# A change to a kernel

A Trainium2 kernel in Tile. Each change is traced through the code before it is run; then its result is given, and at the end why.

## The inputs

From the reference program:

~~~python
D_MODEL = 1024
BATCH = 1
SEQ = 2048
DEPTH = 1
GRID_W = 64
CTX_LEN = 256
D_MIX = D_MODEL
RET_DIM = 64
RET_WIDTH = D_MIX // 2
RET_HEADS = RET_WIDTH // RET_DIM
RWKV_DIM = 64
RWKV_WIDTH = D_MIX - RET_WIDTH
RWKV_HEADS = RWKV_WIDTH // RWKV_DIM
DECAY_LORA = 64
ICLR_LORA = 64
GATE_LORA = 128
CHUNK = 128
CONV_W = 3
N_EXPERTS = 16
EC_CAPACITY = 2
D_EXPERT = D_MODEL
ROPE_BASE = 10000.0
NORM_EPS = 1e-6
RWKV_GN_EPS = 64e-5
RET_COLS = 5 * RET_WIDTH
RWKV_SPLITS = (RWKV_WIDTH, RWKV_WIDTH, RWKV_WIDTH, DECAY_LORA, DECAY_LORA, ICLR_LORA, GATE_LORA, GATE_LORA)
RWKV_COLS = sum(RWKV_SPLITS)
D_IN = RET_COLS + RWKV_COLS
kernel_name = 'hybrid_retention_rwkv7_ecmoe_dit_layer'
_drawn_inputs = setup_inputs
def setup_inputs(seed: int = 0) -> dict:
    key = jax.random.key(seed)
    ks = jax.random.split(key, 24)
    nrm = lambda k, shape, s: s * jax.random.normal(k, shape, jnp.float32)
    L, D, W, E, F = DEPTH, D_MODEL, RWKV_WIDTH, N_EXPERTS, D_EXPERT
    return {
        'x': nrm(ks[0], (BATCH, SEQ, D), 1.0),
        'c': nrm(ks[1], (BATCH, D), 1.0),
        'ctx': nrm(ks[2], (BATCH, CTX_LEN, D), 1.0),
        'c_ctx': nrm(ks[3], (D,), 1.0),
        'w_mod': nrm(ks[4], (L, D, 6 * D), 0.5 * D ** -0.5),
        'b_mod': nrm(ks[5], (L, 6 * D), 0.02),
        'norm_gains': 1.0 + nrm(ks[6], (L, 4, D), 0.1),
        'w_in': nrm(ks[7], (L, D, D_IN), D ** -0.5),
        'rwkv_conv': jnp.array([0.3, 1.0, 0.3], jnp.float32)[None, :, None] + nrm(ks[8], (L, CONV_W, RWKV_COLS), 0.05),
        'rwkv_w0': jnp.linspace(-6.0, -1.0, W, dtype=jnp.float32) + nrm(ks[9], (L, 2, W), 0.1),
        'rwkv_w2': nrm(ks[10], (L, 2, DECAY_LORA, W), 0.5 * DECAY_LORA ** -0.5),
        'rwkv_a0': nrm(ks[11], (L, W), 0.1),
        'rwkv_a2': nrm(ks[12], (L, ICLR_LORA, W), 0.5 * ICLR_LORA ** -0.5),
        'rwkv_g2': nrm(ks[13], (L, 2, GATE_LORA, W), GATE_LORA ** -0.5),
        'rwkv_k_k': 0.85 + nrm(ks[14], (L, W), 0.05),
        'rwkv_k_a': 1.0 + nrm(ks[15], (L, W), 0.05),
        'rwkv_r_k': nrm(ks[16], (L, W), 0.1),
        'rwkv_lnx_w': 1.0 + nrm(ks[17], (L, W), 0.1),
        'rwkv_lnx_b': nrm(ks[18], (L, W), 0.02),
        'w_out': nrm(ks[19], (L, D_MIX, D), D_MIX ** -0.5),
        'w_router': nrm(ks[20], (L, D, E), D ** -0.5),
        'w_gate': nrm(ks[21], (L, E, D, F), D ** -0.5),
        'w_up': nrm(ks[22], (L, E, D, F), D ** -0.5),
        'w_down': nrm(ks[23], (L, E, F, D), F ** -0.5),
    }
def setup_inputs(seed=0):
    import zlib
    import numpy as np
    out = dict(_drawn_inputs(seed))
    spreads = {}
    factors = {'rwkv_lnx_b': 6.423}
    for name, (base, spread) in spreads.items():
        noise = np.random.default_rng([zlib.crc32(name.encode()), seed]).standard_normal(out[name].shape)
        drawn = base * np.exp(spread * noise) if base else spread * noise
        out[name] = __import__('jax').numpy.asarray(drawn.astype(out[name].dtype))
    for name, factor in factors.items():
        out[name] = (out[name] * factor).astype(out[name].dtype)
    return out
~~~

## The kernel

This version passes the check below. Parts that the changes do not touch are left out, as marked.

~~~python
from contextlib import ExitStack
import numpy as np
import concourse.bass as bass
import concourse.tile as tile
from concourse import mybir
from concourse._compat import with_exitstack
F32 = mybir.dt.float32
F32R = mybir.dt.float32r
BF16 = mybir.dt.bfloat16
I32 = mybir.dt.int32
AF = mybir.ActivationFunctionType
OP = mybir.AluOpType
AX = mybir.AxisListType
PSUM = bass.MemoryType.PSUM
D = 1024
# ... lines 16 to 68 left out
def body(ctx: ExitStack, tc, a, out, scratch, stop=None, only=None):
# ... lines 70 to 99 left out
    def columns_phase():
        with ExitStack() as es:
# ... lines 102 to 104 left out
            u.wp = es.enter_context(tc.tile_pool(name="uw", bufs=2))
# ... lines 106 to 126 left out
            raw = pool.tile([128, 128], F32, name="praw")
            nc.vector.memset(raw, 0.0)
            def rows(r0, src, n):
                nc.gpsimd.dma_start(out=raw[r0:r0 + n, :], in_=src.rearrange("o (n c) -> (o n) c", c=128))
# ... lines 131 to 133 left out
            for t in range(3):
                rows(P_CONV + 16 * t, cv[t:t + 1, 0:1664], 13)
                nc.gpsimd.dma_start(out=raw[P_CONV + 16 * t + 13:P_CONV + 16 * t + 14, 0:64], in_=cv[t:t + 1, 1664:1728])
# ... lines 137 to 142 left out
            def normed(src, n, rows):
# ... lines 144 to 146 left out
                junk = one.tile([128, D], BF16, name="hjunk")
                ss = one.tile([128, 1], F32, name="hss", bufs=4)
                nc.scalar.activation(junk[:n], xt[:n], AF.Square, accum_out=ss[:n])
# ... lines 150 to 158 left out
            def modulated(src, k, s, hi, lo, m):
                h = one.tile([128, 512], F32, name="hh", bufs=2)
                nc.scalar.activation(h[:, :m], src, AF.Identity, scale=s1[:, k, s:s + 1], bias=sh1[:, k, s:s + 1])
# ... lines 162 to 177 left out
            def tiles_of(s, t0, m):
                src = ctx_d if s else x_d
                return [normed(src, 128, [(0, src[t0 + j:t0 + j + 128, :])]) for j in range(0, m, 128)]
# ... lines 181 to 238 left out
            nc.tensor.transpose(pr[:, 0:128], raw, ident)
# ... lines 240 to 297 left out
    def u_cols(u, hi, lo, pieces, between):
# ... lines 299 to 303 left out
        def weights(*cols):
            h = wp.tile([128, KT, 256], F32R, name="whi")
            l = wp.tile([128, KT, 256], F32R, name="wlo")
            n = sum(m for _, m in cols)
            for k in range(0, KT, 2):
                raw = wp.tile([128, 2, 256], F32, name="wraw", bufs=2)
                o = 0
                for c, m in cols:
                    nc.sync.dma_start(out=raw[:, :, o:o + m], in_=wv[:, k:k + 2, c:c + m])
                    o += m
                nc.scalar.copy(out=h[:, k:k + 2, :n], in_=raw[:, :, :n])
                nc.vector.tensor_sub(l[:, k:k + 2, :n], raw[:, :, :n], h[:, k:k + 2, :n].bitcast(F32))
# ... lines 316 to 346 left out
        for pi, (s, t0, n, _) in enumerate(pieces):
# ... lines 348 to 368 left out
        for pi, (s, t0, n, _) in enumerate(pieces):
# ... lines 370 to 387 left out
        for bi in range(0, 12, 2):
# ... lines 389 to 391 left out
            for j in range(2):
# ... lines 393 to 396 left out
                for pi, (s, t0, n, _) in enumerate(pieces):
# ... lines 398 to 458 left out
    def in_order(op):
        return lambda *args, **kw: tc.keep_in_program_order(op(*args, **kw))
    mm, turn = in_order(nc.tensor.matmul), in_order(nc.tensor.transpose)
    SLOTS = 14
    RAWS = 3
    class Ordered:
        def __init__(self, engine):
            self.engine = engine
        def __getattr__(self, name):
            return in_order(getattr(self.engine, name))
    vec, act = Ordered(nc.vector), Ordered(nc.scalar)
    def rwkv():
        with ExitStack() as es:
# ... lines 472 to 495 left out
            class Job:
# ... lines 497 to 500 left out
                def loads(self):
                    d, col = self.d, self.col
                    def load(src, x):
                        nc.sync.dma_start(out=x.rearrange("p (h t) -> p h t", h=4),
                                          in_=src[:, :, col:col + NB].rearrange("h p t -> p h t"))
                        return x
                    self.cum = load((g.sf, g.sb)[d], one.tile([128, 1024], F32, name="cum"))
                    self.ar = one.tile([128, 2, 1024], F32, name="ar", bufs=3)
                    load(g.nkk, self.ar[:, 0])
                    if not self.ctx:
                        load(g.r, self.ar[:, 1])
                def loads_b(self):
                    col = self.col
                    self.bk = one.tile([128, 8, 4, C], F32, name="bk")
                    for z in range(2):
                        for src, o in ((g.b, 3 * z), (g.km, 1 + z)):
                            for m in range(2):
                                t0 = col + 128 * m + 64 * z
                                nc.sync.dma_start(out=self.bk[:, m:8:2, o, :],
                                                  in_=src[:, :, t0:t0 + C].rearrange("h p t -> p h t"))
# ... lines 521 to 550 left out
                def product(self, m, q):
# ... lines 552 to 555 left out
                    ps = [pps.tile([128, 4, 128], F32, name="pA", bufs=2) for _ in range(2)]
# ... lines 557 to 565 left out
                def corners(self, q):
                    d, xp = self.d, self.e[:, 0:512].rearrange("p (t j) -> p t j", j=32)
                    for b2 in range(2):
                        r0 = 64 * q + 32 * b2
                        src = self.ab[r0:r0 + 32, q].rearrange("p m h (y z t) -> p t y z (m h)", y=2, z=2)[:, :, b2]
                        vec.transpose(out=xp[r0:r0 + 32].rearrange("p t j -> p (t j)"), in_=self.rev(src))
# ... lines 572 to 611 left out
                    self.at = one.tile([128, 2, 4, 128], F32, name="at")
# ... lines 613 to 768 left out
            for _ in chain:
                fill(F_END)
            for _ in columns:
# ... lines 772 to 774 left out
    def ret_columns(es, stage):
        wp = es.enter_context(tc.tile_pool(name="rw", bufs=KT))
# ... lines 777 to 809 left out
        def raw_weights(j, k, raw):
            nc.sync.dma_start(out=raw, in_=wv[:, k, W * j:W * j + W])
            return raw
        def weights(raw):
            hi, lo = wp.tile([128, W], F32R, name="rwh"), wp.tile([128, W], F32R, name="rwl")
            act.copy(out=hi, in_=raw)
            vec.tensor_sub(lo, raw, hi.bitcast(F32))
# ... lines 817 to 875 left out
    late = ctx.enter_context(tc.tile_pool(name="late", bufs=1))
    logits = late.tile([128, NT, 16], F32, name="logits")
    def out_phase():
        with ExitStack() as es:
            one = es.enter_context(tc.tile_pool(name="o1", bufs=1))
            two = es.enter_context(tc.tile_pool(name="o2", bufs=2))
# ... lines 882 to 898 left out
            def weights():
                nc.scalar.dma_start(out=wr, in_=a["w_router"].rearrange("l (k p) e -> p (l k) e", p=128))
                wo = a["w_out"].rearrange("l (k p) n -> p (l k) n", p=128)
                for k in range(KT):
                    raw = one.tile([128, D], F32, name=("xt", "h2", "hT")[k % 3])
                    nc.scalar.dma_start(out=raw, in_=wo[:, k, :])
                    nc.scalar.copy(out=wh[:, k, :], in_=raw)
                    nc.vector.tensor_sub(wl[:, k, :], raw, wh[:, k, :].bitcast(F32))
                for i, (name, src) in enumerate((("gt", g.mod[0:1, :]), ("sh2", g.mod[1:2, :]), ("sc2", g.mod[2:3, :]))):
                    nc.scalar.dma_start(out=rows[name], in_=bcast(src, D))
# ... lines 909 to 935 left out
            class Chunk:
# ... lines 937 to 979 left out
                    py = pps.tile([128, 2, 512], F32, name="py", bufs=1)
# ... lines 981 to 1005 left out
                        ps = pps.tile([128, 4, 128], F32, name="pb", bufs=2)
                        for s in range(4):
                            turn(ps[:, s, :], self.lat[:, 512 * j + 128 * s:512 * j + 128 * s + 128], ident)
                        js = slice(4 * j, 4 * j + 4)
                        nc.scalar.copy(out=lh[:, js], in_=ps)
                        nc.vector.tensor_sub(ll[:, js], ps, lh[:, js].bitcast(F32))
                def mix(self, j):
                    if j == 0:
                        self.pm = pps.tile([128, 2, 512], F32, name="pm", bufs=1)
                    for k in range(KT):
                        for z, (x, w) in enumerate(((self.lh, wh), (self.lh, wl), (self.ll, wh))):
                            mm(self.pm[:, j, :], x[:, k, :], w[:, k, 512 * j:512 * j + 512],
                               start=(k == 0 and z == 0), stop=(k == KT - 1 and z == 2))
                def norms(self):
                    xt = one.tile([128, D], F32, name="xt")
                    nc.sync.dma_start(out=xt, in_=x_d[self.r, :])
                    pmf = self.pm.rearrange("p j n -> p (j n)")
                    junk = one.tile([128, D], BF16, name="junk")
                    self.t = t = one.tile([128, D], F32, name="h2")
                    ss = two.tile([128, 1], F32, name="s1_")
                    nc.scalar.activation(junk, pmf, AF.Square, accum_out=ss)
                    rstd(ss, 1.0 / D, eps1)
                    nc.vector.scalar_tensor_tensor(t, pmf, ss, rows["gt"], op0=OP.mult, op1=OP.mult)
                    nc.vector.tensor_add(xt, xt, t)
                    nc.scalar.dma_start(out=g.x1[self.r, :], in_=xt)
                    ss = two.tile([128, 1], F32, name="s2_")
                    nc.scalar.activation(junk, xt, AF.Square, accum_out=ss)
                    rstd(ss, 1.0 / D, eps1)
                    nc.vector.scalar_tensor_tensor(t, xt, ss, rows["sc2"], op0=OP.mult, op1=OP.mult)
                    nc.gpsimd.tensor_add(t, t, rows["sh2"])
                    nc.scalar.dma_start(out=g.h2[self.r, :], in_=t)
                def route(self):
                    hT = one.tile([128, KT, 128], F32, name="hT")
                    for j in range(2):
                        ps = pps.tile([128, 4, 128], F32, name="pb", bufs=2)
                        for s in range(4):
                            turn(ps[:, s, :], self.t[:, 512 * j + 128 * s:512 * j + 128 * s + 128], ident)
                        nc.scalar.copy(out=hT[:, 4 * j:4 * j + 4], in_=ps)
                    pl = pps.tile([128, 16], F32, name="pb", bufs=2)
                    for k in range(KT):
                        mm(pl, hT[:, k, :], wr[:, k, :], start=(k == 0), stop=(k == KT - 1))
                    nc.vector.tensor_copy(logits[:, self.i, :], pl)
            ch = [Chunk(i) for i in range(NT)]
            on = lambda i: 0 <= i < NT
            for i in range(-2, NT + 1):
                if on(i):
                    ch[i].split()
                if on(i + 2):
                    ch[i + 2].turns()
                if on(i + 1):
                    if i == -1:
                        nc.scalar.dma_start(out=lnw, in_=bcast(a["rwkv_lnx_w"], W))
                    ch[i + 1].loads()
                    ch[i + 1].outputs(0, Sf)
                if on(i + 2):
                    ch[i + 2].scores()
                if on(i + 1):
                    ch[i + 1].outputs(1, Sf)
                    ch[i + 1].gated()
                    if on(i + 2):
                        Sf = advance(Sf, i + 1)
                if on(i):
                    ch[i].mix(0)
                if on(i):
                    ch[i].mix(1)
                if on(i - 1):
                    ch[i - 1].route()
                if on(i):
                    ch[i].norms()
                if i == -2:
                    weights()
    if only != "m":
        out_phase()
    else:
        d_ = scratch("s_logits", [128, NT * 16])
        nc.sync.dma_start(out=logits.rearrange("p t e -> p (t e)"), in_=d_)
    if stop == "o":
        d_ = scratch("s_logits", [128, NT * 16])
        nc.sync.dma_start(out=d_, in_=logits.rearrange("p t e -> p (t e)"))
        return
    g.acc = scratch("s_acc", [T, D])
    E_ = 16
    CAP = 256
    LAST = 5
    def moe_phase():
        with ExitStack() as es:
            keep = es.enter_context(tc.tile_pool(name="mk", bufs=1))
            aux = keep.tile([128, E_, NT, 5], BF16, name="aux")
            pos = keep.tile([128, 2, 128], F32, name="pos")
            slots = keep.tile([128, CAP], BF16, name="slots")
            take = weights(es)
            first = [take(nc.gpsimd) for _ in range(5)]
            with tc.tile_pool(name="tk", bufs=1) as one, tc.tile_pool(name="tkp", bufs=1, space=PSUM) as pps:
                z = one.tile([128, D], F32, name="zero")
                nc.gpsimd.memset(z, 0.0)
                top = one.tile([128, 257], F32, name="top")
                nc.sync.dma_start(out=top, in_=a["c_top"])
                same, before, part = top[:, 0:128], top[:, 128:256], top[:, 256:257]
                ex = one.tile([128, NT, E_], F32, name="ex")
                red = one.tile([128, NT], F32, name="red")
                b16 = lambda x: x[:, :, None].to_broadcast([128, NT, E_])
                nc.vector.tensor_reduce(red, logits, axis=AX.X, op=OP.max)
                nc.vector.tensor_sub(ex, logits, b16(red))
                nc.scalar.activation(ex, ex, AF.Exp)
                nc.vector.tensor_reduce(red, ex, axis=AX.X, op=OP.add)
                nc.vector.reciprocal(red, red)
                nc.vector.tensor_mul(ex, ex, b16(red))
                row = one.tile([16, T], F32, name="row")
                for j in range(4):
                    ps = pps.tile([16, 4, 128], F32, name="pr", bufs=2)
                    for i in range(4):
                        nc.tensor.transpose(ps[:, i, :], ex[:, 4 * j + i, :], ident)
                    nc.scalar.copy(out=row[:, 512 * j:512 * j + 512], in_=ps.rearrange("p i t -> p (i t)"))
                G = one.tile([128, 256], F32, name="G")
                nc.sync.dma_start(out=G, in_=row.rearrange("p (s t) -> p s t", s=8))
                nc.sync.dma_start(out=g.acc.rearrange("(i p) d -> p i d", p=128),
                                  in_=z[:, None, :].to_broadcast([128, NT, D]))
                rest = one.tile([128, E_, NT], F32, name="rest")
                nc.vector.tensor_copy(rest, ex.rearrange("p t e -> p e t"))
                for j in range(3):
                    nc.vector.tensor_copy(aux[:, :, :, 2 + j], rest)
                    if j < 2:
                        nc.vector.tensor_sub(rest, rest, aux[:, :, :, 2 + j])
                nc.vector.tensor_copy(aux[:, :, :, 0], part[:, :, None].to_broadcast([128, E_, NT]))
                for i in range(NT):
                    nc.gpsimd.memset(aux[:, :, i, 1], float(i))
                nc.gpsimd.iota(slots, pattern=[[1, CAP]], base=1, channel_multiplier=0,
                               allow_small_or_imprecise_dtypes=True)
                thr = one.tile([128, 1], I32, name="thr")
                nc.vector.memset(thr, 0)
                junk = one.tile([128, 256], F32, name="tjunk")
                bits = one.tile([128, 3], I32, name="bits")
                for i in range(3):
                    nc.vector.memset(bits[:, i:i + 1], (i + 1) << 28)
                for bit in range(28, -1, -2):
                    tr = one.tile([128, 3], I32, name="trial", bufs=2)
                    nc.vector.tensor_tensor(tr, bits, thr.to_broadcast([128, 3]), op=OP.bitwise_or)
                    cnt = one.tile([128, 3], F32, name="cnt", bufs=2)
                    for i in range(3):
                        nc.vector.tensor_scalar(junk, G, tr[:, i:i + 1].bitcast(F32), 0.0, op0=OP.is_ge, op1=OP.add,
                                                accum_out=cnt[:, i:i + 1])
                    ps = pps.tile([128, 3], F32, name="pc", bufs=2)
                    nc.tensor.matmul(ps, same, cnt, start=True, stop=True)
                    if bit:
                        nc.vector.tensor_scalar(bits, bits, 2, None, op0=OP.logical_shift_right)
                    ok = one.tile([128, 3], I32, name="ok", bufs=2)
                    nc.vector.tensor_scalar(ok, ps, float(CAP), None, op0=OP.is_ge)
                    for i in range(3):
                        nc.vector.copy_predicated(thr, ok[:, i:i + 1], tr[:, i:i + 1])
                th = thr.bitcast(F32)
                gt = one.tile([128, 256], F32, name="gt")
                eq = one.tile([128, 256], F32, name="eq")
                n = one.tile([128, 2], F32, name="n")
                nc.vector.tensor_scalar(gt, G, th, 0.0, op0=OP.is_gt, op1=OP.add, accum_out=n[:, 0:1])
                nc.vector.tensor_scalar(eq, G, th, 0.0, op0=OP.is_equal, op1=OP.add, accum_out=n[:, 1:2])
                ps = pps.tile([128, 2], F32, name="pc", bufs=2)
                nc.tensor.matmul(ps[:, 0:1], same, n[:, 0:1], start=True, stop=True)
                nc.tensor.matmul(ps[:, 1:2], before, n[:, 1:2], start=True, stop=True)
                need = one.tile([128, 1], F32, name="need")
                nc.vector.tensor_scalar(need, ps[:, 0:1], -1.0, float(CAP), op0=OP.mult, op1=OP.add)
                nc.vector.tensor_sub(need, need, ps[:, 1:2])
                ones = one.tile([128, 256], F32, name="tones")
                nc.vector.memset(ones, 1.0)
                cum = one.tile([128, 256], F32, name="tcum")
                nc.vector.tensor_tensor_scan(cum, ones, eq, 0.0, OP.mult, OP.add)
                nc.vector.tensor_scalar(cum, cum, need, None, op0=OP.is_le)
                nc.vector.tensor_mul(eq, eq, cum)
                sel = gt
                nc.vector.tensor_add(sel, sel, eq)
                nc.vector.tensor_tensor_scan(cum, ones, sel, 0.0, OP.mult, OP.add)
                ps = pps.tile([128, 2], F32, name="pc", bufs=2)
                nc.tensor.matmul(ps[:, 0:1], before, cum[:, 255:256], start=True, stop=True)
                offs = one.tile([128, 1], F32, name="offs")
                nc.vector.tensor_copy(offs, ps[:, 0:1])
                nc.vector.scalar_tensor_tensor(sel, cum, offs, sel, op0=OP.add, op1=OP.mult)
                for j in range(2):
                    ps = pps.tile([128, 128], F32, name="pr", bufs=2)
                    nc.tensor.transpose(ps, sel[:, 128 * j:128 * j + 128], ident)
                    nc.vector.tensor_copy(pos[:, j, :], ps)
            experts(es, aux, pos, slots, first, take)
    def weights(es):
        wp = es.enter_context(tc.tile_pool(name="ew", bufs=3))
        hp_ = es.enter_context(tc.tile_pool(name="eh", bufs=5))
        gate_w = a["w_gate"].rearrange("l e (k p) f -> p (l e) k f", p=128)
        up_w = a["w_up"].rearrange("l e (k p) f -> p (l e) k f", p=128)
        down_w = a["w_down"].rearrange("l e (k p) d -> p (l e) k d", p=128)
        def sources():
            for e in range(E_):
                for j in range(4):
                    for w in (gate_w, up_w):
                        yield w[:, e, :, 256 * j:256 * j + 256], KT
                for j in range(4):
                    yield down_w[:, e, 2 * j:2 * j + 2, :], 2
        left = sources()
        def take(engine):
            src, n = next(left)
            v = lambda x: x.rearrange("p (a b) -> p a b", a=n)
            raw = wp.tile([128, 2048], F32, name="ewr")
            nc.sync.dma_start(out=v(raw), in_=src)
            h = hp_.tile([128, 2048], F32R, name="ewh")
            l = hp_.tile([128, 2048], F32R, name="ewl")
            for i in range(2):
                s = slice(1024 * i, 1024 * i + 1024)
                nc.scalar.copy(out=h[:, s], in_=raw[:, s])
                engine.tensor_sub(l[:, s], raw[:, s], h[:, s].bitcast(F32))
            return v(h), v(l)
        return take
    def experts(es, aux, pos, slots, first, take):
        two = es.enter_context(tc.tile_pool(name="e2", bufs=2))
        pps = es.enter_context(tc.tile_pool(name="ep", bufs=1, space=PSUM))
        split = lambda: first.pop(0) if first else take(nc.vector)
        def marks(e):
            oh = two.tile([128, NT, CAP], BF16, name="oh", bufs=1)
            for i in range(NT):
                nc.vector.tensor_scalar(oh[:, i, :], slots, pos[:, i % 2, 8 * e + i // 2:8 * e + i // 2 + 1], None,
                                        op0=OP.is_equal)
            return oh
        def gather(ap, idx, name):
            x = two.tile([128, D], F32, name=name, bufs=3 if name[0] == "f" else 2)
            nc.gpsimd.indirect_dma_start(out=x, out_offset=None, in_=ap,
                                         in_offset=bass.IndirectOffsetOnAxis(ap=idx[:, :1], axis=0))
            return x
        def scatter(ap, idx, x, **kw):
            nc.gpsimd.indirect_dma_start(out=ap, out_offset=bass.IndirectOffsetOnAxis(ap=idx[:, :1], axis=0),
                                         in_=x, in_offset=None, **kw)
        def chosen():
            st = K()
            st.idx, st.gate, st.x = [], [], []
            st.hi = two.tile([128, KT, CAP], F32R, name="xh")
            st.lo = two.tile([128, KT, CAP], F32R, name="xl")
            return st
        def choose(st, e, oh, j):
            ps = pps.tile([128, 256], F32, name="pg", bufs=2)
            for i in range(NT):
                mm(ps[:, 0:5], oh[:, i, 128 * j:128 * j + 128], aux[:, e, i, :], start=(i == 0), stop=(i == NT - 1))
            p5 = two.tile([128, 5], F32, name="p5")
            nc.vector.tensor_copy(p5, ps[:, 0:5])
            idx = two.tile([128, 1], I32, name=f"idx{j}")
            nc.vector.scalar_tensor_tensor(idx, p5[:, 1:2], 128.0, p5[:, 0:1], op0=OP.mult, op1=OP.add)
            st.x.append(gather(g.h2, idx, "xr"))
            gate = two.tile([128, 1], F32, name=f"gate{j}")
            nc.vector.tensor_add(gate, p5[:, 2:3], p5[:, 3:4])
            nc.vector.tensor_add(gate, gate, p5[:, 4:5])
            st.idx.append(idx)
            st.gate.append(gate)
        def turned(st, j, *ks):
            for k in ks:
                ps = pps.tile([128, 2, 128], F32, name="pg", bufs=2)
                for i in range(2):
                    turn(ps[:, i, :], st.x[j][:, 128 * (k + i):128 * (k + i) + 128], ident)
                h = st.hi[:, k:k + 2, 128 * j:128 * j + 128]
                nc.scalar.copy(out=h, in_=ps)
                nc.vector.tensor_sub(st.lo[:, k:k + 2, 128 * j:128 * j + 128], ps, h.bitcast(F32))
        def passes(ps, x, y, first, last):
            for z, (p, q) in enumerate(((x[0], y[0]), (x[0], y[1]), (x[1], y[0]))):
                mm(ps, p, q, start=first and z == 0, stop=last and z == 2)
        gt2 = two.tile([128, D], F32, name="gt2", bufs=1)
        nc.sync.dma_start(out=gt2, in_=bcast(g.mod[3:4, :], D))
        def normed(y, x, engine):
            junk = two.tile([128, D], BF16, name="fj", bufs=1)
            ss = two.tile([128, 1], F32, name="fs")
            nc.scalar.activation(junk, y, AF.Square, accum_out=ss)
            nc.scalar.activation(ss, ss, AF.Sqrt, scale=1.0 / D, bias=eps1)
            nc.vector.reciprocal(ss, ss)
            nc.vector.scalar_tensor_tensor(y, y, ss, gt2, op0=OP.mult, op1=OP.mult)
            engine.tensor_add(y, y, x)
        loaded, normal, left = [], [], list(range(NT))
        def whole(more):
            for r, y in normal:
                nc.sync.dma_start(out=out[r, :], in_=y)
            normal.clear()
            for r, y, x in loaded:
                normed(y, x, nc.gpsimd)
                normal.append((r, y))
            loaded.clear()
            if more and left:
                i = left.pop(0)
                r = slice(128 * i, 128 * i + 128)
                y, x = (two.tile([128, D], F32, name=n, bufs=3) for n in ("fy", "fx"))
                nc.sync.dma_start(out=y, in_=g.acc[r, :])
                nc.sync.dma_start(out=x, in_=g.x1[r, :])
                loaded.append((r, y, x))
        oh = marks(0)
        st = chosen()
        for j in range(2):
            choose(st, 0, oh, j)
        for j in range(2):
            turned(st, j, 0, 2, 4, 6)
        for e in range(E_):
            late = e >= E_ - LAST
            nxt = chosen() if e + 1 < E_ else None
            hh = two.tile([128, KT, CAP], F32R, name="hh", bufs=1)
            hl = two.tile([128, KT, CAP], F32R, name="hl", bufs=1)
            for j in range(4):
                wg, wu = split(), split()
                for i in range(2):
                    fs = slice(128 * i, 128 * i + 128)
                    pg = pps.tile([128, CAP], F32, name="pg", bufs=2)
                    for k in range(KT):
                        passes(pg, [w[:, k, fs] for w in wg], (st.hi[:, k, :], st.lo[:, k, :]), k == 0, k == KT - 1)
                    sg = two.tile([128, CAP], F32, name="sg")
                    nc.scalar.activation(sg, pg, AF.Silu)
                    pu = pps.tile([128, CAP], F32, name="pu", bufs=2)
                    for k in range(KT):
                        passes(pu, [w[:, k, fs] for w in wu], (st.hi[:, k, :], st.lo[:, k, :]), k == 0, k == KT - 1)
                    nc.vector.tensor_mul(sg, sg, pu)
                    f = 2 * j + i
                    nc.scalar.copy(out=hh[:, f, :], in_=sg)
                    nc.vector.tensor_sub(hl[:, f, :], sg, hh[:, f, :].bitcast(F32))
                    if j == 2 and nxt:
# ... lines 1316 to 1322 stand in the diff
                wd = split()
                for i in range(2):
                    f = 2 * j + i
                    for t in range(2):
                        x = [h[:, f, 128 * t:128 * t + 128] for h in (hh, hl)]
                        for d in range(2):
                            passes(po[2 * t + d], x, [w[:, i, 512 * d:512 * d + 512] for w in wd], f == 0, f == KT - 1)
                    for n in ((f,), (6, 7), ())[max(f - 5, 0)] if nxt else ():
                        turned(nxt, n // 4, 2 * (n % 4))
                if late and j < 2:
                    whole(False)
                if late and j == 1:
                    old = [gather(g.acc, idx, "fy") for idx in st.idx]
                    x1 = [gather(g.x1, idx, "fx") for idx in st.idx]
            for t in range(2):
                y = old[t] if late else two.tile([128, D], F32, name="fy", bufs=3)
                for d in range(2):
                    o, p = y[:, 512 * d:512 * d + 512], po[2 * t + d]
                    if late:
                        nc.vector.scalar_tensor_tensor(o, p, st.gate[t], o, op0=OP.mult, op1=OP.add)
                    else:
                        nc.vector.tensor_scalar(o, p, st.gate[t], None, op0=OP.mult)
                if not late:
                    scatter(g.acc, st.idx[t], y, compute_op=OP.add)
                    continue
                if nxt:
                    scatter(g.acc, st.idx[t], y)
                normed(y, x1[t], nc.vector)
                scatter(out, st.idx[t], y)
            if not e:
                gpf = two.tile([128, D], F32, name="fy", bufs=3)
                nc.sync.dma_start(out=gpf, in_=bcast(gains[3:4, :], D))
                nc.gpsimd.tensor_mul(gt2, gt2, gpf)
            st = nxt
    moe_phase()
INS = ["x", "c", "ctx", "c_ctx", "w_mod", "b_mod", "norm_gains", "w_in", "rwkv_conv", "rwkv_w0", "rwkv_w2", "rwkv_a0",
       "rwkv_a2", "rwkv_g2", "rwkv_k_k", "rwkv_k_a", "rwkv_r_k", "rwkv_lnx_w", "rwkv_lnx_b", "w_out", "w_router",
       "w_gate", "w_up", "w_down"]
_OUTS = [((1, 2048, 1024), 'float32')]
def kernel(**inputs):
    import concourse.bacc as _bacc
    from concourse.bass_utils import run_bass_kernel_spmd as _run
    nc = _bacc.Bacc("TRN2", target_bir_lowering=False, num_devices=1)
    arrays, args = {}, {}
    for name in INS:
        arr = np.ascontiguousarray(inputs[name])
        arrays[f"in_{name}_dram"] = arr
        args[name] = nc.dram_tensor(f"in_{name}_dram", arr.shape, mybir.dt.from_np(arr.dtype),
                                    kind="ExternalInput").ap()
    for name, arr in CONSTS.items():
        arrays[f"const_{name}_dram"] = arr
        args["c_" + name] = nc.dram_tensor(f"const_{name}_dram", arr.shape, mybir.dt.from_np(arr.dtype),
                                           kind="ExternalInput").ap()
    shape, dtype = _OUTS[0]
    out = nc.dram_tensor("out_0_dram", shape, mybir.dt.from_np(np.dtype(dtype)), kind="ExternalOutput").ap()
    with tile.TileContext(nc) as tc:
        body(tc, args, out.rearrange("b t d -> (b t) d"),
             lambda name, shape, dt=F32: tc.dram_tile(list(shape), dt, name=name))
    r = _run(nc, [arrays], core_ids=[0])
    return r.results[0]["out_0_dram"]
~~~

## The check

Each version is built for the chip and then run in the instruction-level simulator with its race detector on. The run must end, and the outputs must be finite and agree with the reference within bounds. A version can fail by a data race, a semaphore race, a deadlock, NaN or inf, wrong values, a read of memory that it has not written, or a refusal by the build. The simulator fills memory that was never written with NaN and refuses most reads of bytes that still belong to an earlier tile. Tile gives a tile its slot at its first write; tiles of one tag take their slots in the order in which the code first writes them, while other ready work may be reordered; a deadlock over slots is found when the kernel is built.

## Change 1, to the kernel above

~~~diff
--- before.py
+++ after.py
@@ -1316,7 +1316,7 @@
                         choose(nxt, e + 1, oh, i)
                 if j == 1 and e + 1 < E_:
                     oh = marks(e + 1)
-                if late and j in (0,1,2,3):
+                if late and j in (0,1,2):
                     whole(True)
             po = [pps.tile([128, 512], F32, name=f"po{i}", bufs=1) for i in range(4)]
             for j in range(4):
~~~

### Trace

1. The single hunk changes `if late and j in (0,1,2,3):` to `if late and j in (0,1,2):`, guarding `whole(True)` in the gate/up loop of the last experts. It touches the list `left`, the tags "fy" and "fx" (`bufs=3`), reads of `g.acc` and `g.x1`, and stores to `out`. No PSUM bank, shape or weight tile changes.

2. What `whole` does. It stores every entry of `normal` by `nc.sync.dma_start(out=out[r, :], in_=y)`, norms every entry of `loaded` and moves it to `normal`. Then, only under `if more and left:`, it runs `left.pop(0)` and loads that one row tile. So each `whole(True)` takes at most one tile of 128 rows, and `whole(False)` takes none.

3. Number of tiles. `left` is `list(range(NT))`. The code views `g.acc`, of T rows, as `"(i p) d -> p i d"` with p=128 and NT blocks, and the sequence has 2048 rows, so NT is 16. `late = e >= E_ - LAST` with E_ = 16 and LAST = 5 holds for e = 11, 12, 13, 14, 15.

4. Calls before the change: four per late expert, 20 in all. Tiles 0-3 at e=11, 4-7 at e=12, 8-11 at e=13, 12-15 at e=14, and e=15 finds `left` empty. The passing code had slack of four calls.

5. Calls after the change: three per late expert, 15 in all. e=11 takes 0, 1, 2; e=12 takes 3, 4, 5; e=13 takes 6, 7, 8; e=14 takes 9, 10, 11; e=15 takes 12, 13, 14. Tile 15 stays in `left`. The slack of four does not absorb the loss of five.

6. Does anything else drain `left`? The other calls are `whole(False)` under `if late and j < 2`, which cannot pop. After the expert loop `moe_phase()` simply ends. Lines 1316 to 1322 are covered by the diff's context and the loop around it, and the visible ones deal with `choose` and `marks`; the few before them are not printed. No printed line drains the list.

7. Is `out` for rows 1920 to 2047 written elsewhere? `scatter(out, st.idx[t], y)` runs for late experts only, since early ones `continue` after adding into `g.acc`. Each late expert writes 256 chosen rows, so five write at most 1280 of 2048 rows. With random routing, a row escapes all five with a chance near (7/8)^5, about 0.51, so about 65 of the 128 rows of tile 15 get no write at all. Covering all 128 by accident is not credible. No printed line pre-fills `out`; the zero fill targets `g.acc`.

8. Could the shorter drain leave a tile half done or a slot stuck? Within one late expert: j=0 loads A; j=1 norms A and loads B; j=2 stores A, norms B, loads C; j=3 does nothing. Then the first `whole(False)` stores B and norms C, and the second stores C. Both lists are empty before `old = [gather(g.acc, idx, "fy") ...]`. At most three "fy" tiles are held, as before, and each releases at its own store, so the slots give no cycle.

9. New timing: dense loads now occur at e=15. They read `g.acc` after e=14 has written it through `if nxt: scatter(g.acc, ...)`, true for e=11 to 14, so tiles 12-14 carry those experts' contributions. Their stores are emitted before the e=15 scatter to `out`. This repeats the relation e=14 had to e=13, through the same tracked accesses, so tiles 0-14 stay right. At e=15 no `nxt` work is issued, which removes neighbours and adds none.

10. Kind of failure. The unwritten rows exist only in the DRAM output; no kernel instruction reads them, so no on-chip read is refused. The simulator fills never-written memory with NaN, so those rows come back as NaN. If the output buffer held finite bytes instead, the same rows would be wrong values.

11. Weighing: the uncovered tile 15 is certain on every schedule, while steps 8 and 9 found no race or deadlock ahead of it. The forecast is NaN in the output rows of 1920 to 2047 that no late expert chose, with finite wrong values as the lesser possibility.

Verdict before the run: it produces NaN or inf (chance of passing: 2 in 100).

### Result

The version produced NaN or inf.

~~~text
output 0 (1, 2048, 1024): relative error nan (under 2e-2 is asked for); farthest at (0, 1920, 0): nan for -0.41301077604293823; 61440 of 2097152 elements are not finite
~~~

## Trying a fix

Steps 5 to 7 found this fault: (0, 1920, 0) is the first element of tile 15, and 61440 non-finite elements equal 60 rows of 1024, near step 7's 65. A repair needs sixteen loads at three per late expert: six late experts.

~~~diff
--- before.py
+++ after.py
@@ -1087,5 +1087,5 @@
     E_ = 16
     CAP = 256
-    LAST = 5
+    LAST = 6
     def moe_phase():
         with ExitStack() as es:
~~~

Late experts become 10 to 15, giving 18 calls: e=10 to 14 load tiles 0 to 14, and e=15 loads tile 15 at j=0, norms it at j=1 and stores it at j=2, before its scatter. Expert 10 newly takes the gather and plain scatter path, as expert 11 already did. Slot counts do not change. The remaining risk is a race or slot cycle from the shifted order; the repeated pattern makes that small. Chance of passing: 92 in 100.

The patched version passed the check.

The run confirms the coverage: eighteen calls over six late experts reach all sixteen tiles. The patched version was not run on a chip. The patch cures the fault and keeps `j in (0,1,2)` whole. It gives up expert 10's accumulating scatter, which becomes a gather of `g.acc`, a scaled add and a plain scatter. Two calls find `left` empty. No other place needs mending.

## Why change 1 failed

The rule is the code's own coverage arithmetic: `whole(True)` pops at most one row tile, and the scatters to `out` reach only rows that late experts chose, so the number of such calls must be at least NT for every row to be sure of a write. It comes from the single `left.pop(0)` under `if more and left:`, with no drain after the expert loop.

Before the change, four calls in each of five late experts left a margin over NT. The constant `LAST` and the tuple of `j` together set that count, and the change moved one without the other.

A chip would be harmed too (not run): no instruction stores the rows left over, so they would hold whatever bytes were there.

The trace in hindsight. Steps 3 to 5 and 7 decided it and hold. One side remark is false. Step 6 says of the lines before the visible ones that "the few before them are not printed"; the kernel prints up to `if j == 2 and nxt:`, and the hunk's context begins with that branch's `choose(nxt, e + 1, oh, i)` and covers the whole gap, so no line there is hidden. The conclusion that nothing drains `left` is thereby firmer. The result settles the doubt in step 10: the output came back non-finite. Steps 8 and 9 named no fault, and the patched version, which keeps at most three loads per late expert, passed with none reported.

To carry over. When a change cuts the calls that drain a work list one item at a time, multiply calls per trip by trips and compare with the list's length, then check whether any other write covers the leftover output rows.
